# A change to a kernel

A Trainium2 kernel in Tile. Each change is traced through the code before it is run; then its result is given, and at the end why.

## The inputs

From the reference program:

~~~python
D_MODEL = 1024
BATCH = 1
SEQ = 512
DEPTH = 1
DEC_BATCH = 8
DEC_SEQ = 4
PAST_LEN = 4096
PAGE_SIZE = 128
D_RNN = D_MODEL
N_LRU_BLOCKS = 8
LRU_BLOCK = D_RNN // N_LRU_BLOCKS
CONV_LRU = 4
LRU_C = 8.0
N_HEADS = 8
N_KV = 2
HEAD_DIM = D_MODEL // N_HEADS
WINDOW = 128
N_BUCKETS = 32
MAX_EXACT = N_BUCKETS // 2
MAX_DISTANCE = 128
D_FF = 4 * D_MODEL
CONV_FF = 3
EPS = 1e-6
Q_COLS = N_HEADS * HEAD_DIM
KV_COLS = N_KV * HEAD_DIM
IN_COLS = D_RNN + Q_COLS + 2 * KV_COLS + 2 * D_MODEL
kernel_name = "hawk_swa_sink_convffn_step"
_drawn_inputs = setup_inputs
def setup_inputs(seed: int = 0) -> dict:
    key = jax.random.key(seed)
    ks = jax.random.split(key, 32)
    nrm = lambda k, shape, s: s * jax.random.normal(k, shape, jnp.float32)
    u = jax.random.uniform(ks[20], (DEPTH, D_RNN), jnp.float32, 0.9, 0.999)
    sa = u ** (1.0 / LRU_C)
    return {
        "x_prompt": nrm(ks[0], (BATCH, SEQ, D_MODEL), 1.0),
        "x_sample": nrm(ks[1], (DEC_BATCH, DEC_SEQ, D_MODEL), 1.0),
        "state_lru_h": nrm(ks[2], (DEPTH, DEC_BATCH, D_RNN), 0.5),
        "state_lru_conv": nrm(ks[3], (DEPTH, DEC_BATCH, CONV_LRU - 1, D_RNN), 1.0),
        "cache_win_k": nrm(ks[4], (DEPTH, DEC_BATCH, WINDOW, N_KV, HEAD_DIM), 1.0),
        "cache_win_v": nrm(ks[5], (DEPTH, DEC_BATCH, WINDOW, N_KV, HEAD_DIM), 1.0),
        "state_ffn_conv": nrm(ks[6], (DEPTH, DEC_BATCH, CONV_FF - 1, 2 * D_FF), 1.0),
        "norm_mix_pre": 1.0 + nrm(ks[7], (DEPTH, D_MODEL), 0.05),
        "norm_mix_post": 1.0 + nrm(ks[8], (DEPTH, D_MODEL), 0.05),
        "norm_ffn_pre": 1.0 + nrm(ks[9], (DEPTH, D_MODEL), 0.05),
        "norm_ffn_post": 1.0 + nrm(ks[10], (DEPTH, D_MODEL), 0.05),
        "w_in": nrm(ks[11], (DEPTH, D_MODEL, IN_COLS), D_MODEL ** -0.5),
        "conv_lru_w": nrm(ks[12], (DEPTH, CONV_LRU, D_RNN), CONV_LRU ** -0.5),
        "conv_lru_b": nrm(ks[13], (DEPTH, D_RNN), 0.01),
        "lru_wr": nrm(ks[14], (DEPTH, N_LRU_BLOCKS, LRU_BLOCK, LRU_BLOCK), LRU_BLOCK ** -0.5),
        "lru_br": nrm(ks[15], (DEPTH, D_RNN), 0.1),
        "lru_wi": nrm(ks[16], (DEPTH, N_LRU_BLOCKS, LRU_BLOCK, LRU_BLOCK), LRU_BLOCK ** -0.5),
        "lru_bi": nrm(ks[17], (DEPTH, D_RNN), 0.1),
        "lru_lambda": jnp.log(sa) - jnp.log1p(-sa),
        "w_lru_o": nrm(ks[18], (DEPTH, D_RNN, D_MODEL), D_RNN ** -0.5),
        "w_attn_o": nrm(ks[19], (DEPTH, Q_COLS, D_MODEL), Q_COLS ** -0.5),
        "w_out": nrm(ks[21], (DEPTH, D_MODEL, D_MODEL), D_MODEL ** -0.5),
        "attn_sink": nrm(ks[22], (DEPTH, N_HEADS), 1.0),
        "rel_bias": nrm(ks[23], (N_BUCKETS, N_HEADS), 0.5),
        "w_up": nrm(ks[24], (DEPTH, D_MODEL, 2 * D_FF), D_MODEL ** -0.5),
        "ffn_conv_w": nrm(ks[25], (DEPTH, CONV_FF, 2 * D_FF), CONV_FF ** -0.5),
        "ffn_conv_b": nrm(ks[26], (DEPTH, 2 * D_FF), 0.01),
        "w_down": nrm(ks[27], (DEPTH, D_FF, D_MODEL), D_FF ** -0.5),
    }
def setup_inputs(seed=0):
    import zlib
    import numpy as np
    out = dict(_drawn_inputs(seed))
    spreads = {}
    factors = {'ffn_conv_b': 6.958}
    for name, (base, spread) in spreads.items():
        noise = np.random.default_rng([zlib.crc32(name.encode()), seed]).standard_normal(out[name].shape)
        drawn = base * np.exp(spread * noise) if base else spread * noise
        out[name] = __import__('jax').numpy.asarray(drawn.astype(out[name].dtype))
    for name, factor in factors.items():
        out[name] = (out[name] * factor).astype(out[name].dtype)
    return out
~~~

## The kernel

This version passes the check below. Parts that the changes do not touch are left out, as marked.

~~~python
import math
from contextlib import ExitStack
import numpy as np
import concourse.bass as bass
import concourse.tile as tile
from concourse import mybir
from concourse.masks import make_identity
from concourse._compat import with_exitstack
F32 = mybir.dt.float32
F32R = mybir.dt.float32r
AF = mybir.ActivationFunctionType
ALU = mybir.AluOpType
AX = mybir.AxisListType
P = 128
D = 1024
KD = D // P
SEQ = 512
DB = 8
DT = 4
NS = DB * DT
NT = SEQ + NS
HALF = ((0, 256), (256, NT))
HALF2 = ((0, 272), (272, NT))
HN = 272
BP = SEQ - HN
NH = 8
NKV = 2
HD = 128
WIN = 128
NBK = 32
# ... lines 31 to 33 left out
NEG = -1.0e30
EPS = 1e-6
SCALE = HD ** -0.5
SKEY = 2 * WIN + NKV * NS
# ... lines 38 to 59 left out
FB = (1.0,)
LASTS = 4
HELD = 5
TY = 1
TX = 4
DNS = 5
LAST_PLACES = {29: ('p3', 'p1', 'a22'), 30: ('p3', 'p1', 'a22'), 31: ('p1', 'a22')}
FIRST = 5
# ... lines 68 to 74 stand in the diff
def _bucket(d):
    n = np.maximum(d, 0)
    nf = np.maximum(n, 1).astype(np.float32)
    large = 16 + (np.log(nf / np.float32(16)) / np.float32(math.log(8.0)) * np.float32(16)).astype(np.int32)
    return np.where(n < 16, n, np.minimum(large, NBK - 1))
def _shape_constants():
    t = np.arange(WIN)
    ohp = np.zeros((NBK, WIN), np.float32)
    ohp[_bucket(WIN - 1 - t), t] = 1.0
    ohs = np.zeros((DT, NBK, SKEY), np.float32)
    msk = np.full((2, DB // 2, NH, DT, SKEY), NEG, np.float32)
    for tq in range(DT):
        for kv in range(NKV):
            hs = slice(4 * kv, 4 * kv + 4)
            for j in range(WIN):
                dd = tq + WIN - j
                if 0 <= dd < WIN:
                    ohs[tq, _bucket(np.array(dd)), kv * WIN + j] = 1.0
                    msk[:, :, hs, tq, kv * WIN + j] = 0.0
            for b in range(DB):
                for tk in range(DT):
                    dd = tq - tk
                    if 0 <= dd < WIN:
                        col = 2 * WIN + kv * NS + b * DT + tk
                        ohs[tq, _bucket(np.array(dd)), col] = 1.0
                        msk[b // 4, b % 4, hs, tq, col] = 0.0
    hsel = np.zeros((NH, DB // 2, NH, DT), np.float32)
    for h in range(NH):
        hsel[h, :, h, :] = 1.0
    return {
        "c_ohp": ohp,
        "c_ohs": ohs.reshape(DT * NBK, SKEY),
        "c_msk": msk.reshape(2, P, SKEY),
        "c_hsel": hsel.reshape(NH, P),
    }
@with_exitstack
def hawk_step(ctx, tc, I, O):
    nc = tc.nc
    act, dve, pool, pe = nc.scalar, nc.vector, nc.gpsimd, nc.tensor
    keep = ctx.enter_context(tc.tile_pool(name="const", bufs=1))
# ... lines 115 to 117 left out
    rp = ctx.enter_context(tc.tile_pool(name="raw", bufs=RAW_BUFS))
# ... lines 119 to 124 left out
    cp = mixer.enter_context(tc.tile_pool(name="mixer_const", bufs=1))
    mixer.enter_context(tc.manual_schedule(engines={act.engine, dve.engine, pool.engine}))
    def S(name, dt=F32):
        return sp.tile([P, SLOT], dt, tag="s", name=name)
    def T(name, dt=F32):
        return tp.tile([P, FLAT + 4], dt, tag="t", name=name)
    def RAW(name):
        return rp.tile([P, D], F32, tag="raw", name=name)
    def PM(name):
        return psm.tile([P, 512], F32, tag="mm", name=name)
    def PX(name):
        return psx.tile([P, 512], F32, tag="aux", name=name)
    def SM(name, shape, tag="sm"):
        return smp.tile(shape, F32, tag=tag, name=name)
    def f32(ap):
        return ap.bitcast(F32)
    def mm(out, l, r, start, stop):
        pe.matmul(out, l, r, start=start, stop=stop)
    def sub(out, a, b):
        dve.tensor_tensor(out=out, in0=a, in1=b, op=ALU.subtract)
    def mul(out, a, b):
        dve.tensor_tensor(out=out, in0=a, in1=b, op=ALU.mult)
    def add(out, a, b):
# ... lines 148 to 154 stand in the diff
    def sides():
        for e in sorted((e for e in side if e[0] <= now[0]), key=lambda e: e[:2]):
            try:
                e[0] = now[0] + (next(e[2]) or 1)
            except StopIteration:
                side.remove(e)
    def tick(target=0, dt=1):
        now[0] += dt
# ... lines 163 to 171 stand in the diff
            f()
        last.clear()
# ... lines 174 to 183 stand in the diff
    def wsrc(key):
        kind = key[0]
        if kind in ("wr", "wi"):
            return I["lru_" + kind][0, 4 * key[1]:4 * key[1] + 4].rearrange("n c d -> c n d")
        w = {"in": w_in, "lo": I["w_lru_o"][0], "ao": I["w_attn_o"][0], "out": I["w_out"][0]}[kind]
        c = key[-1]
        return w[:, c * P:(c + 1) * P].rearrange("(k p) n -> p k n", p=P)
    qkv_order = (16, 18, 8, 9, 10, 11, 17, 19, 12, 13, 14, 15)
    order = [("in", c) for c in qkv_order]
    order += [("in", c) for c in range(8)]
    order += [("in", 28 + c) for c in range(5)] + [("wg", 0)] + [("in", 28 + c) for c in range(5, 8)]
    order += [("ao", c) for c in range(8)] + [("wg", 1)]
    order += [("in", 20 + c) for c in range(8)]
    order += [("lo", c) for c in range(8)]
    order += [("out", c) for c in range(8)]
    wpos = {k: i for i, k in enumerate(order)}
    in_slots = {("out", c) for c in range(3, 8)} | {("in", c) for c in qkv_order[3:FIRST]}
    wraw, wunits, wnext = {}, {}, [0]
    def wname(i):
        return "_".join(str(z) for z in order[i])
    def wload(i):
        key = order[i]
        raw = wraw[i] = rp.tile([P, KD, P], F32, tag="raw", name="raw_" + wname(i))
        if key[0] == "wg":
            for z, nme in enumerate(("lru_wr", "lru_wi")):
                nc.sync.dma_start(out=raw[:, 4 * z:4 * z + 4, :],
                                  in_=I[nme][0, 4 * key[1]:4 * key[1] + 4].rearrange("n c d -> c n d"))
        else:
            nc.sync.dma_start(out=raw, in_=wsrc(key))
    def wclaim(target):
        target = min(target, 2 * len(order))
        for i in range(len(wraw), min(len(order), (target + 1) // 2 + 2)):
            if target:
                wload(i)
# ... lines 218 to 224 stand in the diff
            if order[i] in in_slots:
                t_ = S(f"w{x}{u}_{wname(i)}", F32R)[:, 0:512]
                t_ = t_.rearrange("p (k n) -> p k n", k=4)
            else:
# ... lines 229 to 235 stand in the diff
        (eng or dve).tensor_tensor(out=hl[1], in0=raw, in1=f32(hl[0]), op=ALU.subtract)
    def upto(key, a, look):
        return 2 * (wpos[key] + look) + a + 1
    class Full:
        def __init__(self, name, half=HALF):
            self.name, self.half, self.t = name, half, {}
        def alloc(self, k):
            new = S if k or self.name not in APART else (lambda nm, dt: cp.tile([P, SLOT], dt, name=nm))
            self.t[k] = (new(f"{self.name}H{k}", F32R), new(f"{self.name}L{k}", F32R))
            return self.t[k]
        def get(self, k, a, j):
            lo, hi = self.half[a]
            return self.t[k][j][:, lo:hi]
    class Pairs:
        half = HALF2
        def __init__(self, name):
            self.name, self.t = name, {}
        def get(self, k, a, j):
# ... lines 254 to 259 stand in the diff
            wh, wl = (wunits[2 * wpos[key] + k // 4][j][:, k % 4, :] for j in range(2))
            xh, xl = X.get(k, a, 0), X.get(k, a, 1)
            mm(ps[:, :n], wh, xh, k == 0, False)
            mm(ps[:, :n], wh, xl, False, False)
            mm(ps[:, :n], wl, xh, False, k == KD - 1)
    def step(key, X, a, done, target=None, look=2, quick=False):
        first_ = key == order[0] and a == 0
        ps = first_ps if first_ else PM("pm" + "_".join(str(z) for z in key) + f"_{a}")
        if first_:
            pass
        elif quick:
            mmhalf(ps, key, X, a, range(4))
            now[0] += 0.5
# ... lines 273 to 282 stand in the diff
    TOK = [(i * P, P, xp[i * P:(i + 1) * P, :]) for i in range(4)] + [(SEQ, NS, xs)]
    rows_a = cp.tile([32, P], F32, name="rows_a")
    act.dma_start(out=rows_a[0:8, :], in_=I["norm_mix_pre"].rearrange("o (k p) -> (o k) p", p=P))
    warm = keep.tile([P, 1], F32, name="warm")
    act.activation(warm, epst, AF.Sqrt)
    xt = {}
    def xload(i, halves=(0, 1)):
        t0, n, src = TOK[i]
        for z in halves:
            xt[i, z] = S(f"x{i}_{z}")
            nc.sync.dma_start(out=xt[i, z][:n, 0:512], in_=src[:, 512 * z:512 * z + 512])
    raw0 = wraw[0] = rp.tile([P, KD, P], F32, tag="raw", name="raw_" + wname(0))
    for z in range(2):
        xload(0, (z,))
# ... lines 297 to 310 stand in the diff
        nc.sync.dma_start(out=rows_a[r:r + 8, :], in_=I[nme].rearrange("o (k p) -> (o k) p", p=P))
    pv = keep.tile([P, 96], F32, name="pv")
# ... lines 313 to 319 stand in the diff
    for z in range(KEEP):
        dummy(z)
    G_PRE, G_POST, G_FPRE, G_FPOST, C_W, C_B, C_BR, C_BI, C_LAM = 0, 8, 16, 24, 32, 64, 72, 80, 88
    def newton_rstd(r, v, s_, sq):
        act.activation(s_, sq, AF.Sqrt, scale=1.0 / D, bias=epst)
        dve.tensor_scalar(v, sq, 1.0 / D, EPS, ALU.mult, ALU.add)
        dve.reciprocal(r, s_)
        mul(s_, r, r)
        stt(s_, s_, -0.5, v, ALU.mult, ALU.mult)
        stt(r, s_, 1.5, r, ALU.add, ALU.mult)
    h = Full("h")
    for k in range(KD):
        h.alloc(k)
    ss = cp.tile([P, 4, 5], F32, name="ss")
    dve.memset(ss, 1.0)
    def xsquare(i, z, on_act):
        n = TOK[i][1]
        j_, x_, o_ = T(f"jk{i}_{z}")[:n, 0:512], xt[i, z][:n, 0:512], ss[:n, z, i:i + 1]
        if on_act:
            act.activation(j_, x_, AF.Square, accum_out=o_)
        else:
            dve.scalar_tensor_tensor(out=j_, in0=x_, scalar=1.0, in1=x_, op0=ALU.mult, op1=ALU.mult, accum_out=o_)
    def xsquares(i):
        xsquare(i, 0, True)
        xsquare(i, 1, False)
# ... lines 345 to 351 left out
    def hsplit(k, a, ps):
        g = pv[:, G_PRE + k:G_PRE + k + 1]
        act.activation(h.get(k, a, 0), ps, AF.Copy, scale=g)
        stt(h.get(k, a, 1), ps, g, f32(h.get(k, a, 0)), ALU.mult, ALU.subtract)
    xsquare(0, 0, True)
    xsquare(1, 0, False)
    act.copy(pv[:, 0:8], ps0[:, 0:8])
    u0, u1 = wclaim(2)
    first_ps = PM("pm_first")
    def first_mm(k, i0, i1, start=False, stop=False):
        mm(first_ps[:, :256], wunits[k // 4][i0][:, k % 4, :], h.get(k, 0, i1), start, stop)
    ps_ta = []
    def turn_a(z):
        for kk in (2 * z, 2 * z + 1):
# ... lines 366 to 388 stand in the diff
    def keep_a(k):
        act.copy(xn[k][:, 0:256], ps_ta[k // 2][:, k % 2 * 256:k % 2 * 256 + 256])
    def keep_b(k, ps):
        (dve.tensor_copy if k % 4 > 1 else act.copy)(xn[k][:, 256:NT], ps[:, :288])
    def put_away():
# ... lines 394 to 400 stand in the diff
            ps = PX(f"ps_tb{k}")
            for i in (2, 3, 4):
                t0, n, _ = TOK[i]
                pe.transpose(ps[:, t0 - 256:t0 - 256 + n], xtile(i, k), ident[:n, :n])
            tb.append(ps)
            last.append(lambda k=k, ps=ps: hsplit(k, 1, ps[:, :288]))
        last.extend(lambda k=k, ps=tb[k]: keep_b(k, ps) for k in ks)
    def roots(i0, i1):
        dg = T(f"dg_{i0}")
        t0 = TOK[i0][0]
        spans = [(TOK[i][0] - t0, TOK[i][1], i) for i in range(i0, i1)]
        n = spans[-1][0] + spans[-1][1]
        last.append(lambda: xrstd(i0, i1))
        for o, w, i in spans:
# ... lines 415 to 425 stand in the diff
        last.extend(lambda k=k: keep_a(k) for k in range(6))
        yield
        turn_b(range(4))
        last.extend(lambda k=k: keep_a(k) for k in (6, 7))
        yield
        turn_b(range(4, KD))
        last.extend(lambda i=i: xsquares(i) for i in (3, 4))
        yield
        yield from roots(2, 5)
        dve.tensor_scalar(rq, ss[:, 1, 0:4], SCALE, None, ALU.mult)
    rows_b = cp.tile([64, P], F32, name="rows_b")
    nc.sync.dma_start(out=rows_b[0:32, :], in_=I["conv_lru_w"].rearrange("o t (k p) -> (o t k) p", p=P))
    for r, nme in ((32, "conv_lru_b"), (40, "lru_br"), (48, "lru_bi"), (56, "lru_lambda")):
        nc.sync.dma_start(out=rows_b[r:r + 8, :], in_=I[nme].rearrange("o (k p) -> (o k) p", p=P))
    fv = keep.tile([P, 256], F32, name="fv")
    rows_f = cp.tile([P, 2, P], F32, name="rows_f")
    fw = I["ffn_conv_w"].rearrange("o t (k p) -> (o t k) p", p=P)
    nc.sync.dma_start(out=rows_f[:, 0, :], in_=fw[0:128, :])
    nc.sync.dma_start(out=rows_f[0:64, 1, :], in_=fw[128:192, :])
    nc.sync.dma_start(out=rows_f[64:128, 1, :], in_=I["ffn_conv_b"].rearrange("o (k p) -> (o k) p", p=P))
    cc = cp.tile([P, 8], F32, name="cc")
    cneg = cp.tile([P, 8], F32, name="cneg")
    la = cp.tile([P, 8], F32, name="la")
    lz = cp.tile([P, 8], F32, name="lz")
    lz2 = cp.tile([P, 8], F32, name="lz2")
    st_rows = [S(f"st_rows{z}") for z in range(2)]
    for z, t_ in enumerate(st_rows):
        zs = slice(512 * z, 512 * z + 512)
        nc.sync.dma_start(out=t_[0:24, 0:512], in_=I["state_lru_conv"][0, :, :, zs].rearrange("b i d -> (b i) d"))
        nc.sync.dma_start(out=t_[24:32, 0:512], in_=I["state_lru_h"][0, :, zs])
    stT = cp.tile([P, KD, 32], F32, name="stT")
    def params():
        ps = PX("ps_rows")
        pe.transpose(ps[:, 0:32], rows_a[:, :], ident[:32, :32])
        pe.transpose(ps[:, 32:96], rows_b[:, :], ident[:64, :64])
        pe.transpose(ps[:, 128:256], rows_f[:, 0, :], ident)
        pe.transpose(ps[:, 256:384], rows_f[:, 1, :], ident)
        px = PX("ps_st")
        for k in range(KD):
            pe.transpose(px[:, k * 32:(k + 1) * 32], st_rows[k // 4][:32, (k % 4) * P:(k % 4 + 1) * P], ident[:32, :32])
# ... lines 466 to 468 left out
        dve.tensor_copy(stT, px[:, 0:256].rearrange("p (k r) -> p k r", k=KD))
# ... lines 470 to 472 left out
        act.activation(la, la, AF.Exp, scale=-1.0)
# ... lines 474 to 476 left out
        pmul = lambda o, x, y: pool.tensor_tensor(out=o, in0=x, in1=y, op=ALU.mult)
        pmul(lz, lz, la)
        pmul(lz2, lz, lz)
        pool.tensor_scalar(cc, lz2, 1.0 / 17.0, 1.0 / 15.0, ALU.mult, ALU.add)
# ... lines 481 to 484 left out
        pool.tensor_scalar(la, lam, -1.0, 0.0, ALU.mult, ALU.max)
        pool.tensor_scalar(cc, cc, 2.0, None, ALU.mult)
        pool.tensor_tensor(out=cc, in0=cc, in1=la, op=ALU.add)
        pool.tensor_scalar(cneg, cc, -8.0, None, ALU.mult)
        pool.tensor_scalar(cc, cc, 8.0, None, ALU.mult)
        yield
    sinkb = cp.tile([P, NH], F32, name="sinkb")
    nc.sync.dma_start(out=sinkb, in_=I["attn_sink"].partition_broadcast(P))
    sink8 = cp.tile([NH, 1], F32, name="sink8")
    nc.sync.dma_start(out=sink8, in_=I["attn_sink"].rearrange("o h -> h o"))
    hsel = cp.tile([NH, P], F32, name="hsel")
    nc.sync.dma_start(out=hsel, in_=I["c_hsel"])
    sinkr = cp.tile([P, 1], F32, name="sinkr")
    lt = cp.tile([P, DB // 2, NH, DT], F32, name="lt")
    pool.memset(lt, 0.0)
    rel4 = cp.tile([P, NH], F32, name="rel4")
    for t in range(DT):
        nc.sync.dma_start(out=rel4[32 * t:32 * t + 32, :], in_=I["rel_bias"])
    biasS = cp.tile([P, 2, SKEY], F32, name="biasS")
# ... lines 504 to 517 stand in the diff
            for b in range(DB // 2):
                pool.tensor_copy(lt[32 * t:32 * t + 32, b, :, t], rel4[32 * t:32 * t + 32, :])
        ohs = T("ohs")[:, 0:SKEY]
        nc.sync.dma_start(out=ohs, in_=I["c_ohs"])
        mk = []
        for g in range(2):
            m_ = T(f"mk{g}")[:, 0:SKEY]
            nc.sync.dma_start(out=m_, in_=I["c_msk"][g])
            mk.append(m_)
        yield 2
        ps = PX("ps_bs")
        mm(ps[:, 0:SKEY], lt.rearrange("p b h t -> p (b h t)"), ohs, True, True)
        mm(ps[:, 384:385], hsel, sink8, True, True)
# ... lines 531 to 535 left out
    def load_rep(hp):
        r = rscr[2 * hp:2 * hp + 2, :]
        pool.dma_start(out=rrep[hp], in_=bass.AP(r.tensor, r.offset, [[3 * WIN, 2], [0, P], [1, 3 * WIN]]))
    def load_btab(hp):
        bt = S(f"btab{hp}")[:, 0:512].rearrange("p (h j) -> p h j", h=2)
        src = rrep[hp][:, :, :]
        a = bass.AP(src.tensor, src.offset + WIN - 1, [[3 * WIN - 1, P], [3 * WIN * P, 2], [1, 2 * WIN]])
        pool.dma_start(out=bt, in_=a)
        btab[hp] = bt
    def cache_shift():
        for src, dst in (("cache_win_k", "s_win_k"), ("cache_win_v", "s_win_v")):
            act.dma_start(out=O[dst][0, :, 0:WIN - DT, :, :].rearrange("b j k d -> b (j k d)"),
                           in_=I[src][0, :, DT:WIN, :, :].rearrange("b j k d -> b (j k d)"))
        yield
    qs = cp.tile([P, DB, NH, DT], F32, name="qs")
    kn = cp.tile([P, NKV, NS], F32, name="kn")
    vn = cp.tile([P, NKV, NS], F32, name="vn")
    Q, K, V, A = Full("q"), Full("k"), Full("v"), Full("a")
    def split_ps(X, k, a, ps, extra=()):
        n = HALF[a][1] - HALF[a][0]
        act.activation(X.get(k, a, 0), ps[:, :n], AF.Copy)
        for dst, src in extra:
            act.copy(dst, src)
        sub(X.get(k, a, 1), ps[:, :n], f32(X.get(k, a, 0)))
    def scaled(dst, ps, a):
        lo, hi = HALF[a]
        mul(dst, ps[:, :hi - lo], rep[:, lo:hi])
# ... lines 563 to 568 left out
    def k_out(kv, kt):
        px = PX(f"pk{kv}")
        pe.transpose(px[:, 0:P], kt, ident)
# ... lines 572 to 576 left out
    def k_done(kv, a, ps):
        t = T(f"ks{kv}_{a}")
        scaled(t[:, 0:HALF[a][1] - HALF[a][0]], ps, a)
        if a == 0:
            K.alloc(kv)
            last.append(lambda: split_ps(K, kv, a, t))
        else:
            kt = SM(f"klast{kv}", [P, P])
            last.append(lambda: split_ps(K, kv, a, t, [(kn[:, kv, :], t[:, 256:288]), (kt, t[:, 128:256])]))
            start_at(now[0] + 2, k_out(kv, kt))
    vtmp = {}
    def v_tok(kv, v):
        px = PX(f"pv{kv}")
        for n in range(4):
            pe.transpose(px[:, n * P:(n + 1) * P], v[:, n * P:(n + 1) * P], ident)
        yield
        vh, vl = V.alloc(kv)
        act.activation(vh[:, 0:512], px, AF.Copy)
# ... lines 595 to 599 left out
    def v_done(kv, a, ps):
        lo, hi = HALF[a]
        if a == 0:
            vtmp[kv] = T(f"v{kv}")
        v = vtmp[kv]
        scaled(v[:, lo:hi], ps, a)
        if a == 1:
            act.copy(vn[:, kv, :], v[:, SEQ:NT])
            start_at(now[0] + 1, v_tok(kv, v))
    def softmax_a(s3, nh, sink, nm):
        st = SM("st_" + nm, [P, 6, 2], "st")
        mx, ng, sm, dn, ex = (st[:, z, :nh] for z in range(5))
        dve.tensor_reduce(mx, s3, AX.X, ALU.max)
        dve.tensor_tensor(out=mx, in0=mx, in1=sink, op=ALU.max)
        dve.tensor_scalar(ng, mx, -1.0, None, ALU.mult)
        sub(dn, sink, mx)
        for j in range(nh):
            act.activation(s3[:, j, :], s3[:, j, :], AF.Exp, bias=ng[:, j:j + 1], accum_out=sm[:, j:j + 1])
        act.activation(ex, dn, AF.Exp)
        return sm, ex
    def softmax_b(s3, nh, sm, ex):
# ... lines 621 to 627 stand in the diff
            mul(qs[:, :, hd, :], qs[:, :, hd, :], r)
        yield
    pvps = {}
    def attn_unit(hp, n):
        kv, np_ = hp // 2, n // 2
        nk = 1 if n == 0 else 2
        w = nk * P
        k0 = (n + 1) * P - w
        kh, kl = (K.t[kv][j][:, k0:k0 + w] for j in range(2))
        ps = PX(f"psc{hp}_{n}")
        for j in range(2):
            qh, ql = (Q.t[2 * hp + j][z][:, n * P:(n + 1) * P] for z in range(2))
            o = ps[:, j * w:(j + 1) * w]
            mm(o, qh, kh, True, False)
            mm(o, ql, kh, False, False)
            mm(o, qh, kl, False, True)
        yield
        s = T(f"s{hp}_{n}")
        s3 = s[:, 0:2 * w].rearrange("p (h j) -> p h j", h=2)
        stt(s3, ps[:, 0:2 * w].rearrange("p (h j) -> p h j", h=2), rq[:, n:n + 1], btab[hp][:, :, 2 * WIN - w:2 * WIN],
            ALU.mult, ALU.add)
        se = softmax_a(s3, 2, sinkb[:, 2 * hp:2 * hp + 2], f"{hp}_{n}")
        yield
        softmax_b(s3, 2, *se)
        yield
        pt = PX(f"pt{hp}_{n}")
        for ch in range(nk):
            for j in range(2):
                pe.transpose(pt[:, (2 * ch + j) * P:(2 * ch + j + 1) * P], s3[:, j, ch * P:(ch + 1) * P], ident)
        yield
        tH, tL = T(f"tH{hp}_{n}", F32R), T(f"tL{hp}_{n}", F32R)
        act.activation(tH[:, 0:2 * w], pt[:, 0:2 * w], AF.Copy)
        sub(tL[:, 0:2 * w], pt[:, 0:2 * w], f32(tH[:, 0:2 * w]))
        yield
        if n % 2 == 0:
            pvps[hp] = PX(f"pvp{hp}_{np_}")
        pvp = pvps[hp]
        o = pvp[:, (n % 2) * 256:(n % 2 + 1) * 256]
        for ch in range(nk):
            vh, vl = (V.t[kv][z][:, k0 + ch * P:k0 + (ch + 1) * P] for z in range(2))
            th, tl = (x[:, ch * 256:(ch + 1) * 256] for x in (tH, tL))
            mm(o, vh, th, ch == 0, False)
            mm(o, vl, th, False, False)
            mm(o, vh, tl, False, ch == nk - 1)
        if n % 2 == 1:
            yield
            for j in range(2):
                hd = 2 * hp + j
# ... lines 676 to 678 left out
                oh, ol = (A.get(hd, 0, z) if np_ == 0 else A.t[hd][z][:, 256:512] for z in range(2))
                oh, ol = (x.rearrange("p (n q) -> p n q", n=2) for x in (oh, ol))
                act.activation(oh, src, AF.Copy)
                sub(ol, src, f32(oh))
    vnt = cp.tile([NKV * NS, HD], F32, name="vnt")
    pso = [None]
    def sample_rows():
        px = PX("pkn")
        pe.transpose(px[:64, 0:P], kn.rearrange("p k n -> p (k n)"), ident)
        pe.transpose(px[:64, P:2 * P], vn.rearrange("p k n -> p (k n)"), ident)
# ... lines 689 to 692 left out
        for t_, dst in ((knt, "s_win_k"), (vnt, "s_win_v")):
# ... lines 694 to 696 left out
    def sample_attn(g):
# ... lines 698 to 705 left out
        for half in range(2):
# ... lines 707 to 713 left out
        for half in range(2):
            kt = S(f"kcT{g}{half}")
            act.activation(kt[:, 0:512], pxs[half], AF.Copy)
            kcT.append(kt)
        yield
        ps = PX(f"pss{g}")
        qg = qs[:, 4 * g:4 * g + 4, :, :].rearrange("p b h t -> p (b h t)")
        mm(ps[:, 2 * WIN:SKEY], qg, kn.rearrange("p k n -> p (k n)"), True, True)
        for b in range(4):
            mm(ps[32 * b:32 * b + 32, 0:2 * WIN], qs[:, 4 * g + b, :, :].rearrange("p h t -> p (h t)"),
               kcT[b // 2][:, (b % 2) * 256:(b % 2) * 256 + 256], True, True)
        yield
        s = T(f"ss{g}")
        stt(s[:, 0:SKEY], ps[:, 0:SKEY], SCALE, biasS[:, g, :], ALU.mult, ALU.add)
        s3 = s[:, 0:SKEY].rearrange("p (o j) -> p o j", o=1)
        se = softmax_a(s3, 1, sinkr, f"smp{g}")
        yield
        softmax_b(s3, 1, *se)
        yield
        px = PX(f"pst{g}")
        pe.transpose(px[:, 0:P], s[:, 0:P], ident)
        pe.transpose(px[:, P:2 * P], s[:, P:2 * P], ident)
        pe.transpose(px[:64, 2 * P:3 * P], s[:, 2 * P:SKEY], ident)
        yield
        pt = T(f"spt{g}")
        dve.tensor_copy(pt[:, 0:2 * P], px[:, 0:2 * P])
        dve.tensor_copy(pt[:64, 2 * P:3 * P], px[:64, 2 * P:3 * P])
        po = PX(f"pso{g}")
        mm(po[:, 0:HD], pt[:64, 2 * P:3 * P], vnt, True, False)
        for kv in range(NKV):
            for b in range(4):
                mm(po[32 * b:32 * b + 32, 0:HD], pt[:, kv * P + 32 * b:kv * P + 32 * b + 32],
                   vraw[:, b, kv * HD:(kv + 1) * HD], False, kv == NKV - 1)
        yield
        so = T(f"so{g}")[:, 0:HD]
        dve.tensor_copy(so, po[:, 0:HD])
        yield
        px = PX(f"psot{g}")
        pe.transpose(px[:, 0:P], so, ident)
        yield
        ov = px[:, 0:P].rearrange("p (b h t) -> p b h t", b=4, h=NH)
        for hd in range(NH):
            oh, ol = (A.t[hd][z][:, SEQ + 16 * g:SEQ + 16 * g + 16].rearrange("p (b t) -> p b t", b=4)
                      for z in range(2))
            act.activation(oh, ov[:, :, hd, :], AF.Copy)
            sub(ol, ov[:, :, hd, :], f32(oh))
    stage = cp.tile([P, KD, 36], F32, name="stage")
    L = Full("l", HALF2)
    xrt, xc, rg, lt_t = {}, {}, {}, {}
    def xr_done(c, a, ps):
        if a == 0:
            xr = xrt[c] = T(f"xr{c}")
            pool.memset(xr[:, 0:3], 0.0)
            pool.tensor_copy(xr[:, SEQ + 3:SEQ + 3 + 7 * DB].rearrange("p (b i) -> p b i", b=DB)[:, :, 0:3],
                             stT[:, c, 0:24].rearrange("p (b i) -> p b i", b=DB))
            scaled(xr[:, 3:259], ps, 0)
            return
        xr = xrt[c]
        smpv = xr[:, SEQ + 3:SEQ + 3 + 7 * DB].rearrange("p (b i) -> p b i", b=DB)
        mul(xr[:, 259:515], ps[:, 0:256], rep[:, 256:512])
        mul(smpv[:, :, 3:7], ps[:, 256:288].rearrange("p (b t) -> p b t", b=DB),
            rep[:, SEQ:NT].rearrange("p (b t) -> p b t", b=DB))
# ... lines 776 to 782 stand in the diff
        for t in range(1, 4):
            wv = pv[:, C_W + 8 * t + c:C_W + 8 * t + c + 1]
            stt(xc[c][:, 0:FLAT], xr[:, t:t + FLAT], wv, xc[c][:, 0:FLAT], ALU.mult, ALU.add)
        pool.tensor_copy(stage[:, c, 0:3], xr[:, SEQ:SEQ + 3])
        pool.tensor_copy(stage[:, c, 3:27].rearrange("p (b i) -> p b i", b=DB), smpv[:, :, 4:7])
    def gates(c):
        xH, xL = T(f"xcH{c}", F32R), T(f"xcL{c}", F32R)
        act.activation(xH[:, 0:FLAT], xc[c][:, 0:FLAT], AF.Copy)
        sub(xL[:, 0:FLAT], xc[c][:, 0:FLAT], f32(xH[:, 0:FLAT]))
        rg[c] = cp.tile([P, SLOT], F32, name=f"rg{c}") if c < RG_APART else S(f"rg{c}")
        yield
        pss = []
        for z in range(2):
            wh, wl = (wunits[2 * wpos["wg", c // 4] + z][j][:, c % 4, :] for j in range(2))
            for a in range(2):
                f0 = slice(a * (FLAT // 2), (a + 1) * (FLAT // 2))
                ps = PX(f"pg{z}{a}_{c}")
                o = ps[:, :FLAT // 2]
                mm(o, wh, xH[:, f0], True, False)
                mm(o, wh, xL[:, f0], False, False)
                mm(o, wl, xH[:, f0], False, True)
                pss.append(ps)
        yield
        ig = T(f"ig{c}")
        for z, bcol, dst in ((0, C_BR, rg[c]), (1, C_BI, ig)):
# ... lines 808 to 813 stand in the diff
        t1 = lt_t[c] = T(f"lt{c}")[:, 0:FLAT]
        act.activation(r_t := T(f"th{c}")[:, 0:FLAT], r, AF.Tanh, scale=cc[:, c:c + 1])
        act.activation(r, r, AF.Exp, scale=cneg[:, c:c + 1])
        a2 = t1
        pool.tensor_tensor(out=a2, in0=r, in1=r, op=ALU.mult)
        yield
        stt(t1, a2, 1.0, r_t, ALU.add, ALU.mult)
        dve.tensor_scalar(t1, t1, 0.0, None, ALU.max)
        pool.memset(t1[:, 0:1], 1.0)
    def lru_scan(c):
        r, t1, ix = rg[c], lt_t[c], xc[c]
        act.activation(t1, t1, AF.Sqrt)
        pool.tensor_tensor(out=ix[:, 0:FLAT], in0=ix[:, 0:FLAT], in1=t1, op=ALU.mult)
# ... lines 827 to 830 left out
        hs = T(f"hs{c}")
        dve.tensor_tensor_scan(hs[:, 0:FLAT], r[:, 0:FLAT], ix[:, 0:FLAT], 0.0, ALU.mult, ALU.add)
# ... lines 833 to 835 left out
        oh, ol = (x[:, SEQ:NT].rearrange("p (b t) -> p b t", b=DB) for x in (lh, ll))
        act.activation(lh[:, 0:SEQ], hs[:, 0:SEQ], AF.Copy)
        act.activation(oh, hv[:, :, 0:4], AF.Copy)
# ... lines 839 to 842 left out
    def lru_states():
        o_t = rp.tile([36, D], F32, tag="raw", name="lru_rows")
        for hf in range(2):
            px = PX(f"plr{hf}")
            for j in range(4):
                pe.transpose(px[:36, j * P:(j + 1) * P], stage[:, 4 * hf + j, :], ident)
            yield
            dve.tensor_copy(o_t[:, hf * 512:(hf + 1) * 512], px[:36, :])
        pool.dma_start(out=O["p_lru_conv"][0, 0], in_=o_t[0:3, :])
        pool.dma_start(out=O["s_lru_conv"][0].rearrange("b i d -> (b i) d"), in_=o_t[3:27, :])
        pool.dma_start(out=O["p_lru_h"][0], in_=o_t[27:28, :])
        pool.dma_start(out=O["s_lru_h"][0], in_=o_t[28:36, :])
        yield
    def once(f, *args):
        f(*args)
# ... lines 858 to 869 stand in the diff
    start_at(19, sample_rows())
    start_at(SAMPLE[0] - 4, scale_qs())
    for g in range(2):
        start_at(SAMPLE[g] - 3, sample_attn(g))
    for c in range(8):
        start_at(GATES[c], gates(c))
        start_at(EXPS[c], lru_exp(c))
        start_at(SCANS[c], lru_scan(c))
    handlers = {16: (k_done, 0), 17: (k_done, 1), 18: (v_done, 0), 19: (v_done, 1)}
    for hd in range(NH):
# ... lines 880 to 883 left out
    for z, c in enumerate(qkv_order[:FIRST]):
        step(("in", c), h, 0, in_done(c), target=2 * z + 4 if z + 2 <= FIRST else 2 * FIRST)
    for z, c in enumerate(qkv_order[:FIRST]):
        step(("in", c), h, 1, in_done(c), target=2 * FIRST + (0, 2, 4, 6, 6)[z])
    for c in qkv_order[FIRST:]:
# ... lines 889 to 891 left out
        for a in range(2):
            step(("in", c), h, a, lambda a, ps, c=c: xr_done(c, a, ps))
    sg, gl = {}, {}
    def gate_done(dst, c, name, raw):
        def f(a, ps):
            lo, hi = HALF[a]
            if a == 0:
# ... lines 899 to 905 stand in the diff
    for c in range(8):
        raw = 42 + 2 * c < GATES[0] + 1
        for a in range(2):
            step(("in", 28 + c), h, a, gate_done(sg, c, "ga", raw), look=1 if now[0] + 1 >= GATES[0] else 2)
        if raw:
            start_at(GATES[0] + c + 1, once(gate_later, sg, c))
    def ao_done(c):
        def f(a, ps):
            lo, hi = HALF[a]
            mul(sg[c][:, lo:hi], sg[c][:, lo:hi], ps[:, :hi - lo])
        return f
    for c in range(8):
        for a in range(2):
            step(("ao", c), A, a, ao_done(c), look=1 if now[0] + 1 <= GATES[3] + 2 else 2)
    for c in range(8):
        raw = 75 + 2 * c > GATES[7] + 1 and c < 7
        for a in range(2):
            step(("in", 20 + c), h, a, gate_done(gl, c, "gl", raw), look=1 if now[0] + 1 <= GATES[7] + 2 else 2)
        if raw:
            start_at(SCANS[7] + c - 1, once(gate_later, gl, c))
    start_at(now[0] + 8, lru_states())
    x1 = [S(f"x1_{k}") for k in range(KD)]
    def x_again():
        for k in range(KD):
            nc.sync.dma_start(out=x1[k][:, 0:NT], in_=xdram[k])
        yield
    start_at(now[0] + 3, x_again())
    M = Pairs("m")
    def lo_done(c):
        def f(a, ps):
            lo, hi = HALF2[a]
            g = gl[c][:, lo:hi]
            mul(g, g, ps[:, :hi - lo])
            pool.tensor_tensor(out=g, in0=g, in1=sg[c][:, lo:hi], op=ALU.add)
            def split_m():
                act.activation(M.get(c, a, 0), g, AF.Copy)
                sub(M.get(c, a, 1), g, f32(M.get(c, a, 0)))
            late.append(split_m)
# ... lines 944 to 948 left out
    def stats(acc, nch, nm, more=None):
        ps = PX("pst_" + nm)
        for z in range(nch):
            mm(ps[:, z:z + 1], acc[:, z * P:(z + 1) * P], ones[:, 0:1], z == 0, more is None and z == nch - 1)
        for z in range(nch if more is not None else 0):
            mm(ps[:, z:z + 1], more[:, z * P:(z + 1) * P], ones[:, 0:1], False, z == nch - 1)
# ... lines 955 to 958 left out
    def diag(r, n, nm):
        dg = T("dg_" + nm)
        for z in range((n + P - 1) // P):
            w = min(P, n - z * P)
            dve.tensor_scalar(dg[:, z * P:z * P + w], ident[:, :w], r[:, z:z + 1], None, ALU.mult)
        return dg
    def spread(dg, n, nm):
        rep = PX("rep_" + nm)
        mm(rep[:, :n], ones, dg[:, :n], True, True)
# ... lines 968 to 1004 left out
    def norm_chain(a, acc):
# ... lines 1006 to 1008 left out
        with tc.high_priority(offset=HP):
            r = stats(acc, nch, f"m{a}")
            yield YS[a]
            dg = diag(r, n, f"m{a}")
        yield YA[a]
        with tc.high_priority(offset=HP):
            rep = spread(dg, n, f"m{a}")
# ... lines 1016 to 1043 left out
        with tc.high_priority(offset=HP):
            r = stats(acc2, nch, f"f{a}")
            yield YS[a]
            dg = diag(r, n, f"f{a}")
        yield YB[a]
        with tc.high_priority(offset=HP):
            rep = spread(dg, n, f"f{a}")
# ... lines 1051 to 1108 left out
        def f(a, ps):
            lo, hi = HALF2[a]
            n = hi - lo
            act.activation(mt[c][:, lo:hi], ps[:, :n], AF.Copy)
            sq_sum(acc, mt[c][:, lo:hi], n, c == 0, f"wo{a}_{c}")
        return f
    QL = 32 // CH - 1
# ... lines 1116 to 1144 left out
        if key[0] in "eq":
# ... lines 1146 to 1156 left out
        if key in raws:
# ... lines 1158 to 1172 left out
            raws[key] = raw = rp.tile([P, KD, P], F32, tag="raw", name=nm)
# ... lines 1174 to 1180 left out
        if key[0] in "eq":
# ... lines 1182 to 1202 left out
    def do_high(key):
        src, hl = source(key), []
# ... lines 1205 to 1213 left out
    def do_low(key):
        hl, src = usplit[key]
# ... lines 1216 to 1257 left out
    def product(ps, ws, nm, start, stop):
        for k in range(4):
            wh, wl = (ws[j][:, k, :] for j in range(2))
# ... lines 1261 to 1306 left out
    turn, todo = [0], {}
# ... lines 1308 to 1351 left out
        ps, e = pst.setdefault(p_, {}), e_.setdefault(p_, {})
# ... lines 1353 to 1394 left out
    def down(q, c, a, done):
        lo, hi = HALF[a]
        ps = PM(f"pmdn_{q}_{c}_{a}")
        for k in range(CH):
            wh, wl = (usplit["dl", k, c // 4][j][:, c % 4, :] if q == QL else usplit["dn", q, c][j][:, k, :]
# ... lines 1400 to 1406 left out
        def f(a, ps):
            lo, hi = HALF[a]
            if q == 0:
                if a == 0:
                    ft[c] = S(f"ft{c}")
                act.activation(ft[c][:, lo:hi], ps[:, :hi - lo], AF.Copy)
            else:
                add(ft[c][:, lo:hi], ft[c][:, lo:hi], ps[:, :hi - lo])
# ... lines 1415 to 1478 left out
    def finish_b(acc):
        lo, hi = HALF[1]
        n = hi - lo
        dg = diag(stats(acc, 3, "o1", sq7), n, "o1")
        yield FB[0]
        rep = spread(dg, n, "o1")
# ... lines 1485 to 1490 left out
    def rows_t(i):
        t0, nn, _ = TOK[i]
        dst = yp[t0:t0 + nn, :] if i < 4 else ys
# ... lines 1494 to 1503 left out
        def f(a, ps):
            lo, hi = HALF[a]
            n = hi - lo
            f_ = ft[c][:, lo:hi]
            add(f_, f_, ps[:, :n])
            if c < 7:
                sq_sum(acc, f_, n, c == 0, f"ft{a}_{c}")
            else:
                sq_sum(sq7, f_, n, True, "")
# ... lines 1513 to 1522 left out
    def tokens(i, kk):
        ps = PM(f"ptok{i}_{kk}")
        t = slice(i * P, (i + 1) * P)
        for k in range(CH):
            wh, wl = (usplit["dl", k, kk][j].rearrange("p k n -> p (k n)") for j in range(2))
# ... lines 1528 to 1549 left out
    def ends(z):
        ps = PM(f"pend{z}")
        o = ps[:, 0:256]
        for k in range(CH):
            wh, wl = (usplit["dl", k, 1][j].rearrange("p k n -> p (k n)")[:, 256 * z:256 * z + 256]
# ... lines 1555 to 1587 left out
        ps = tokens(i, kk)
# ... lines 1589 to 1632 left out
def kernel(**inputs):
# ... lines 1634 to 1636 left out
    arrays, I, O = {}, {}, {}
    for name in _INS:
        a = np.ascontiguousarray(inputs[name])
        arrays[f"in_{name}_dram"] = a
        I[name] = nc.dram_tensor(f"in_{name}_dram", a.shape, mybir.dt.from_np(a.dtype), kind="ExternalInput").ap()
    for name, a in _shape_constants().items():
        arrays[f"in_{name}_dram"] = a
        I[name] = nc.dram_tensor(f"in_{name}_dram", a.shape, mybir.dt.from_np(a.dtype), kind="ExternalInput").ap()
    for i, (name, shape) in enumerate(_OUTS):
        O[name] = nc.dram_tensor(f"out_{i}_dram", shape, F32, kind="ExternalOutput").ap()
# ... lines 1647 to 1650 left out
~~~

## The check

Each version is built for the chip and then run in the instruction-level simulator with its race detector on. The run must end, and the outputs must be finite and agree with the reference within bounds. A version can fail by a data race, a semaphore race, a deadlock, NaN or inf, wrong values, a read of memory that it has not written, or a refusal by the build. The simulator fills memory that was never written with NaN and refuses most reads of bytes that still belong to an earlier tile. Tile gives a tile its slot at its first write; tiles of one tag take their slots in the order in which the code first writes them, while other ready work may be reordered; a deadlock over slots is found when the kernel is built.

## Change 1, to the kernel above

~~~diff
--- before.py
+++ after.py
@@ -68,7 +68,8 @@
 ATTN = (8, 10, 12, 14, 16, 18, 20, 22, 24, 27, 30, 33, 36, 39, 42, 45)
 SAMPLE = (41, 46)
 WARM = 5
-KEEP = 2
+KEEP = 3
+FILL = 2
 GATES = (51, 53, 55, 57, 73, 74, 75, 76)
 EXPS = (58, 59, 60, 61, 78, 79, 80, 81)
 SCANS = (62, 63, 65, 67, 82, 83, 85, 86)
@@ -148,7 +149,7 @@
         dve.tensor_tensor(out=out, in0=a, in1=b, op=ALU.add)
     def stt(out, a, s_, b, op0, op1):
         dve.scalar_tensor_tensor(out=out, in0=a, scalar=s_, in1=b, op0=op0, op1=op1)
-    side, now, serial, late, last = [], [0], [0], [], []
+    side, now, serial, late, last, mids, after = [], [0], [0], [], [], [], []
     def start_at(t, gen):
         serial[0] += 1
         side.append([t, serial[0], gen])
@@ -163,9 +164,12 @@
         todo = late[:]
         late.clear()
         split = [wsplit_hi(u) for u in wclaim(target)]
-        sides()
         for f in todo:
             f()
+        sides()
+        for f in after:
+            f()
+        after.clear()
         for u in split:
             wsplit_lo(*u)
         for f in last:
@@ -174,10 +178,10 @@
     def flush():
         while side or late:
             tick()
+    ones = keep.tile([P, P], F32, name="ones")
+    pool.memset(ones, 1.0)
     ident = keep.tile([P, P], F32, name="ident")
     make_identity(nc, ident)
-    ones = keep.tile([P, P], F32, name="ones")
-    pool.memset(ones, 1.0)
     epst = keep.tile([P, 1], F32, name="epst")
     pool.memset(epst, EPS)
     w_in, w_up, w_dn = I["w_in"][0], I["w_up"][0], I["w_down"][0]
@@ -218,7 +222,7 @@
         got = list(range(wnext[0], target))
         wnext[0] = max(wnext[0], target)
         return got
-    def wsplit_hi(un):
+    def wsplit_hi(un, eng=None):
         i, u = un // 2, un % 2
         hl = []
         for x in "hl":
@@ -229,7 +233,10 @@
                 t_ = wp.tile([P, 4, P], F32R, tag="w", name=f"w{x}{u}_{wname(i)}")
             hl.append(t_)
         raw = wraw[i][:, 4 * u:4 * u + 4, :]
-        act.activation(hl[0], raw, AF.Copy)
+        if eng is None:
+            act.activation(hl[0], raw, AF.Copy)
+        else:
+            eng.tensor_copy(hl[0], raw)
         wunits[un] = hl
         return raw, hl
     def wsplit_lo(raw, hl, eng=None):
@@ -254,6 +261,17 @@
             if (k // 2, a) not in self.t:
                 self.t[k // 2, a] = [S(f"{self.name}{x}{k // 2}_{a}", F32R) for x in "HL"]
             return self.t[k // 2, a][j][:, (k % 2) * HN:(k % 2 + 1) * HN]
+    def mmhalf_low_last(ps, key, X, a):
+        wh, wl = ([wunits[2 * wpos[key] + k // 4][j][:, k % 4, :] for k in range(KD)] for j in range(2))
+        n = X.half[a][1] - X.half[a][0]
+        for k in range(KD):
+            mm(ps[:, :n], wh[k], X.get(k, a, 0), k == 0, False)
+            mm(ps[:, :n], wh[k], X.get(k, a, 1), False, False)
+        for f in mids:
+            f()
+        mids.clear()
+        for k in range(KD):
+            mm(ps[:, :n], wl[k], X.get(k, a, 0), False, k == KD - 1)
     def mmhalf(ps, key, X, a, ks=range(KD)):
         n = X.half[a][1] - X.half[a][0]
         for k in ks:
@@ -273,10 +291,14 @@
             sides()
             mmhalf(ps, key, X, a, range(4, 8))
             done(a, ps)
+        elif len(wunits) <= 2 * FIRST and a == 0 and key in order[1:3]:
+            mmhalf_low_last(ps, key, X, a)
         else:
             mmhalf(ps, key, X, a)
         tick(upto(key, a, look) if target is None else target, 0.5 if quick else 1)
-        if not quick:
+        if first_:
+            after.append(lambda: mids.append(lambda: done(a, ps)))
+        elif not quick:
             (last if len(wunits) <= 2 * FIRST and a == 0 else late).append(lambda: done(a, ps))
     xp = I["x_prompt"][0]
     xs = I["x_sample"].rearrange("b t d -> (b t) d")
@@ -297,14 +319,14 @@
         xload(1, (z,))
         nc.sync.dma_start(out=raw0[:, 4 * z:4 * z + 4, :], in_=wsrc(order[0])[:, 4 * z:4 * z + 4, :])
     wload(1)
+    relx = cp.tile([NBK, NH], F32, name="relx")
+    nc.sync.dma_start(out=relx, in_=I["rel_bias"])
+    ohp = T("ohp")[:NBK, 0:WIN]
+    nc.sync.dma_start(out=ohp, in_=I["c_ohp"])
     xload(2)
     wload(2)
     xload(3)
     xload(4)
-    relx = cp.tile([NBK, NH], F32, name="relx")
-    nc.sync.dma_start(out=relx, in_=I["rel_bias"])
-    ohp = T("ohp")[:NBK, 0:WIN]
-    nc.sync.dma_start(out=ohp, in_=I["c_ohp"])
     wload(3)
     wload(4)
     for r, nme in ((8, "norm_mix_post"), (16, "norm_ffn_pre"), (24, "norm_ffn_post")):
@@ -313,7 +335,7 @@
     pw = PM("ps_warm")
     ps0 = PX("ps_rows_a0")
     def dummy(z):
-        mm(pw[:, (z % 4) * P:(z % 4 + 1) * P], ones, ident, True, True)
+        mm(pw[:, (z % 4) * P:(z % 4 + 1) * P], ones, ones, True, True)
     for z in range(WARM):
         dummy(z)
     pe.transpose(ps0[:, 0:8], rows_a[0:8, :], ident[0:8, 0:8])
@@ -366,23 +388,29 @@
             ps_ta.append(PX(f"ps_ta{kk}"))
             for q in range(4):
                 pe.transpose(ps_ta[-1][:, q * P:(q + 1) * P], xtile(q % 2, 2 * kk + q // 2), ident)
+    def first_low(z):
+        for k in range(4 * z, 4 * z + 4):
+            first_mm(k, 1, 0, stop=k == KD - 1)
     turn_a(0)
+    for z in range(FILL):
+        dummy(z)
     ks = (0, 2, 1, 3, 4, 6, 5, 7)
     for q, k in enumerate(ks):
-        if q == 4:
-            xsquare(1, 1, False)
-            wsplit_lo(*wsplit_hi(u1), eng=pool)
+        if q in (0, 4):
+            raw, hl = wsplit_hi((u0, u1)[q // 4], eng=dve)
         hsplit(k, 0, ps_ta[k // 2][:, k % 2 * 256:k % 2 * 256 + 256])
-        if q == 0:
-            wsplit_lo(*wsplit_hi(u0), eng=pool)
+        if q in (0, 4):
+            wsplit_lo(raw, hl, eng=pool)
         first_mm(k, 0, 0, start=q == 0)
-        if q:
+        if q not in (0, 4):
             first_mm(ks[q - 1], 0, 1)
-        if q == 2:
+        if q == 3:
+            first_mm(k, 0, 1)
+            first_low(0)
             turn_a(1)
     first_mm(ks[-1], 0, 1)
-    for k in range(KD):
-        first_mm(k, 1, 0, stop=k == KD - 1)
+    first_low(1)
+    xsquare(1, 1, False)
     xn = [S(f"xn{k}") for k in range(KD)]
     xdram = drp.tile([KD, P, NT], F32, name="xdram")
     tb = []
@@ -394,7 +422,7 @@
         for k in range(KD):
             pool.dma_start(out=xdram[k], in_=xn[k][:, 0:NT])
             yield
-    rep = S("rep")
+    rep = cp.tile([P, NT], F32, name="rep")
     rq = cp.tile([P, 4], F32, name="rq")
     def turn_b(ks):
         for k in ks:
@@ -415,11 +443,16 @@
             last.append(lambda o=o, w=w, i=i: dve.tensor_scalar(dg[:, o:o + w], ident[:, :w], ss[:, 1, i:i + 1], None,
                                                                 ALU.mult))
         yield
-        ps = PX(f"ps_rep{i0}")
-        mm(ps[:, 0:n], ones, dg[:, 0:n], True, True)
-        act.copy(rep[:, t0:t0 + n], ps[:, 0:n])
+        def spread_roots():
+            ps = PX(f"ps_rep{i0}")
+            mm(ps[:, 0:n], ones, dg[:, 0:n], True, True)
+            act.copy(rep[:, t0:t0 + n], ps[:, 0:n])
+        if i0:
+            spread_roots()
+        else:
+            mids.insert(0, spread_roots)
     def norms():
-        last.append(lambda: xsquare(0, 1, True))
+        xsquare(0, 1, True)
         yield from roots(0, 2)
         last.append(lambda: xsquares(2))
         yield
@@ -504,14 +537,14 @@
     rscr = drp.tile([NH, 3 * WIN], F32, name="rscr")
     rrep = [drp.tile([2, P, 3 * WIN], F32, name=f"rrep{hp}") for hp in range(4)]
     btab = {}
+    rvec = T("rvec")[:NH, 0:3 * WIN]
     def attn_tables():
+        pool.memset(rvec, NEG)
+        yield
         ps = PX("ps_ohp")
         mm(ps[:NH, 0:WIN], relx, ohp, True, True)
-        rvec = T("rvec")[:NH, 0:3 * WIN]
-        pool.memset(rvec, NEG)
-        yield
-        dve.tensor_copy(rvec[:, WIN:2 * WIN], ps[:NH, 0:WIN])
-        pool.dma_start(out=rscr, in_=rvec)
+        mids.append(lambda: dve.tensor_copy(rvec[:, WIN:2 * WIN], ps[:NH, 0:WIN]))
+        mids.append(lambda: pool.dma_start(out=rscr, in_=rvec))
         yield
     def sample_tables():
         for t in range(DT):
@@ -621,7 +654,7 @@
         add(sm, sm, ex)
         dve.reciprocal(sm, sm)
         for j in range(nh):
-            dve.tensor_scalar(s3[:, j, :], s3[:, j, :], sm[:, j:j + 1], None, ALU.mult)
+            after.append(lambda j=j: act.activation(s3[:, j, :], s3[:, j, :], AF.Copy, scale=sm[:, j:j + 1]))
     def scale_qs():
         r = rep[:, SEQ:NT].rearrange("p (b t) -> p b t", b=DB)
         for hd in range(NH):
@@ -776,7 +809,7 @@
         xc[c] = S(f"xc{c}")
         act.activation(xc[c][:, 0:FLAT], xr[:, 0:FLAT], AF.Identity, bias=pv[:, C_B + c:C_B + c + 1],
                        scale=pv[:, C_W + c:C_W + c + 1])
-        late.append(lambda: xr_taps(c))
+        after.append(lambda: xr_taps(c))
     def xr_taps(c):
         xr = xrt[c]
         smpv = xr[:, SEQ + 3:SEQ + 3 + 7 * DB].rearrange("p (b i) -> p b i", b=DB)
@@ -808,6 +841,7 @@
             for a in range(2):
                 f0 = slice(a * (FLAT // 2), (a + 1) * (FLAT // 2))
                 act.activation(dst[:, f0], pss[2 * z + a][:, :FLAT // 2], AF.Sigmoid, bias=pv[:, bcol + c:bcol + c + 1])
+        yield
         mul(xc[c][:, 0:FLAT], ig[:, 0:FLAT], xc[c][:, 0:FLAT])
     def lru_exp(c):
         r = rg[c][:, 0:FLAT]
@@ -858,12 +892,12 @@
         yield
     start_at(1, norms())
     start_at(13, put_away())
-    start_at(3, attn_tables())
+    start_at(1, attn_tables())
     start_at(9, params())
     start_at(14, cache_shift())
     for hp in range(4):
-        start_at((4, 6, 13, 20)[hp], once(load_rep, hp))
-        start_at((5, 10, 17, 26)[hp], once(load_btab, hp))
+        start_at((2, 4, 11, 18)[hp], once(load_rep, hp))
+        start_at((3, 8, 15, 24)[hp], once(load_btab, hp))
     start_at(12, sample_tables())
     for u, (hp, n) in enumerate((hp, n) for hp in range(4) for n in range(4)):
         start_at(ATTN[u], attn_unit(hp, n))
@@ -899,7 +933,7 @@
                 dst[c] = S(f"{name}{c}")
             scaled(dst[c][:, lo:hi], ps, a)
             if a == 1 and not raw:
-                gate_later(dst, c)
+                start_at(now[0] + 1, once(gate_later, dst, c))
         return f
     def gate_later(dst, c):
         act.activation(dst[c][:, 0:NT], dst[c][:, 0:NT], AF.Sigmoid)
~~~

### Trace

1. The diff in order.
   - Constants: `KEEP` 3, new `FILL` 2.
   - New lists `mids` and `after`. `tick` now runs `todo`, then `sides()`, then `after`, then the low splits, then `last`.
   - `ones` is set before `ident`.
   - `wsplit_hi` takes an engine.
   - `mmhalf_low_last` is new: 16 matmuls, then `mids`, then 8 low matmuls. `step` uses it for `order[1:3]`, and the first step's `done` goes through `after` into `mids`.
   - The `relx` and `ohp` loads move up. Dummies multiply `ones` by `ones`.
   - The first product is reordered, its high splits go to VectorE, and `xsquare(1, 1)` moves later.
   - `rep` leaves tag "s" for its own [P, 544] tile.
   - `roots(0, 2)` puts `spread_roots` in `mids`; `norms` squares at once.
   - `attn_tables` does its memset first, then the matmul, and its copy and DMA go into `mids`.
   - The softmax scaling moves to ScalarE through `after`. `xr_taps` uses `after`. `gates` gains a yield.
   - Starts: `attn_tables` 3 to 1, `load_rep` (4, 6, 13, 20) to (2, 4, 11, 18), `load_btab` to (3, 8, 15, 24).
   - `gate_later` is delayed by one tick.

2. Start-up. `pool.memset(ones, 1.0)` precedes the dummies, so `mm(..., ones, ones, True, True)` reads written bytes. `FILL` dummies write `pw`, columns 0 to 255, before the first write of `pm_first`. `first_ps` is only named earlier, and a slot is taken at first write. These close.

3. First product. Order `ks = (0, 2, 1, 3, 4, 6, 5, 7)`.
   - q=0: split of u0, `hsplit(0)`, low split on GpSimd (SBUF operands only, legal), `first_mm(0, 0, 0, start)`.
   - q=1: k=2 high, then k=0 low of h. q=2: k=1, then 2. q=3: k=3, then 1, then `first_mm(3, 0, 1)`, then `first_low(0)` for k 0 to 3.
   - q=4: k=4 high only, since 3 is already done. q=5: 6, then 4. q=6: 5, then 6. q=7: 7, then 5. Afterwards 7 low, then `first_low(1)` with stop at k=7.
   - Each of the 24 products occurs once, with one start on the first issued. The Trainium skill's PSUM page has that matmul clear the bits and later ones add. The sum is complete.

4. The ticks by hand, with `now` starting at 0.
   - Step 1 (key 16) calls `tick`, so now=1. `norms` squares and enters `roots(0, 2)`, which queues the root and `dg` in `last`. `attn_tables` runs `pool.memset(rvec, NEG)` and yields. The step then does `after.append(...)`, after its tick.
   - Step 2 (key 18) runs `mmhalf_low_last` with `mids` empty. Its tick gives now=2.
   - In that tick `sides()` resumes `norms`, which does `mids.insert(0, spread_roots)`, and `attn_tables`, which issues the `ps_ohp` matmul and appends the copy and the DMA to `mids`. `after` then appends `done` of step 1.
   - Step 3 (key 8) runs `mids` in its middle: spread, copy, DMA, `done`.

5. Does `done` of step 1 read `rep` before it is written? `k_done(0, 0)` calls `scaled`, which reads `rep[:, 0:256]`; `spread_roots` stands at index 0 of `mids`, ahead of it, and writes those 256 columns. Step 2's `done` sits in `last` and runs in tick 3, later still. Closed.

6. PSUM slots. Tag "mm" now holds `pm_first`, step 2's tile and step 3's tile at once, where two sufficed before. The pool sizes are in left-out lines, so this stays open but is not evidence of a fault. Tag "aux": four `ps_ta` tiles are live, `ps_ohp` is a fifth, and `ps_rep0` comes next. Should it need `ps_ohp`'s slot, the releasing reader is the VectorE copy of `rvec`, which depends only on the `ps_ohp` matmul and the memset, and nothing ahead of it on VectorE needs `rep`. No cycle there.

7. The table chain through DRAM: who writes `rscr` before it is read? The only writer is `mids.append(lambda: pool.dma_start(out=rscr, in_=rvec))`, which executes in the middle of step 3. The first reader is `load_rep(0)`, `pool.dma_start(out=rrep[hp], in_=bass.AP(r.tensor, r.offset, ...))`, registered with start 2. `sides()` selects every entry with `e[0] <= now[0]`. At now=2 the entry [2, serial, ...] qualifies, and `once` calls `f(*args)` on its first `next`.

8. Is anything able to push that read past step 3? `load_rep` contains no deferral into `mids`, `last` or `after`. Its serial is above that of `attn_tables`, so in tick 2 it follows the `ps_ohp` matmul and the two appends, but an append issues nothing. The sequence is therefore: tick 2 issues the read of `rscr[0:2]`; step 3 then issues the first write of `rscr`.
   - In the earlier code, `attn_tables` at 3 did its copy and DMA directly in tick 4, and `load_rep(0)` at 4 followed in the same pass. Both starts moved by two, but the write moved further, into `mids`.
   - `load_rep(1)` at tick 4 comes after step 3 and reads written rows. Only hp=0 is early.

9. Consequence. The dependency tracker orders accesses in the order traced, so no edge makes the read wait for a later write; the write would instead be ordered behind the read. `rscr` is a fresh DRAM tile with no earlier write. The read meets bytes that were never written, and a tile without a slot. `rrep[0]` and then `btab[0]` at tick 3 would carry them into the scores of heads 0 and 1.

10. Remaining places.
   - Softmax: `after` runs in the same tick as the `sides()` that filled it, and `pe.transpose` of `s3` comes one yield later, so the scaling precedes it. `act.activation(..., AF.Copy, scale=sm[...])` takes a [P, 1] operand.
   - `xr_done` runs in `todo`, and its taps follow in `after` of the same tick.
   - `scaled` writes both halves of a gate before the delayed `gate_later`. The extra yield in `gates` puts the multiplication one tick later; for c=0 that is tick 54, before `SCANS[0]` = 62, and for c=7 tick 79, before 86.
   - `rep` in its own pool grows SBUF by 2176 bytes, while tag "s" loses a user.

11. Weighing. The early read of `rscr` by `load_rep(0)` is fixed by the traced order and holds on every schedule; the "mm" slot count is only possible trouble. The expected failure is a read of memory not yet written, with a builder refusal or NaN as less likely faces of the same fault.

Verdict before the run: it reads memory that it has not written, or goes out of bounds (chance of passing: 5 in 100).

### Result

The version produced NaN or inf.

~~~text
NonfiniteError: rscr_296 has 98304 nan elements, 100%
~~~

## Trying a fix

Step 8 found this fault. In tick 2 `load_rep(0)` reads two rows of 384 floats of `rscr`, each repeated over 128 partitions: 2 * 128 * 384 = 98304, all NaN. Its read must be traced after the DMA in `mids` of step 3; start 3 is the first tick that guarantees it.

~~~diff
--- before.py
+++ after.py
@@ -897,5 +897,5 @@
     start_at(14, cache_shift())
     for hp in range(4):
-        start_at((2, 4, 11, 18)[hp], once(load_rep, hp))
+        start_at((3, 4, 11, 18)[hp], once(load_rep, hp))
         start_at((3, 8, 15, 24)[hp], once(load_btab, hp))
     start_at(12, sample_tables())
~~~

The third step empties `mids` before its own tick sets `now` to 3, so the write of `rscr` is traced before the read. `load_btab(0)` also starts at 3 but has the higher serial, so it follows `load_rep(0)` and keeps its place among the tag "s" tiles. The build already accepted those slots. The new risk is a GpSimd queue waiting on this DMA chain, or a later fault hidden by the early NaN; both look small. Chance of passing: 88 in 100.

The patched version read memory that it had not written, or went out of bounds.

~~~text
RuntimeError: Attempt to read data for sbuf tensor rep_256 (id: 61) accessed memory that's uninitialized
~~~

### A second try, on top of the first

The first fault is gone: `rscr` no longer appears, and a second fault that it hid now shows. The message names `rep_256`, the tile of `rep = cp.tile([P, NT], ...)`. Its columns 256 to 543 are written by `spread_roots` of `roots(2, 5)`, which `norms` reaches in the `sides()` of tick 7. Step 6 is the first with a = 1; its `done` goes into `late` after tick 6 and runs in the `todo` of tick 7, where `k_done(0, 1)` reads `rep[:, 256:544]`. The change moved `for f in todo` ahead of `sides()`, so that read is now traced before its write. The write has to precede that `done`. Queued in `late` from `sides()` of tick 6, it does, after the `dg` work in `last`; the new order in `tick` stays.

~~~diff
--- before.py
+++ after.py
@@ -443,5 +443,4 @@
             last.append(lambda o=o, w=w, i=i: dve.tensor_scalar(dg[:, o:o + w], ident[:, :w], ss[:, 1, i:i + 1], None,
                                                                 ALU.mult))
-        yield
         def spread_roots():
             ps = PX(f"ps_rep{i0}")
@@ -449,6 +448,7 @@
             act.copy(rep[:, t0:t0 + n], ps[:, 0:n])
         if i0:
-            spread_roots()
-        else:
+            late.append(spread_roots)
+        yield
+        if not i0:
             mids.insert(0, spread_roots)
     def norms():
~~~

Tick 6 has already cleared `late` when `sides()` appends `spread_roots`, and step 6 appends its `done` afterwards, so tick 7 traces the write first. The diagonal tile is complete, as `last` of tick 6 fills it. `roots(0, 2)` keeps its timing, and the "aux" order stays, since no printed entry takes a slot earlier in tick 7. The other printed late readers find their inputs from earlier ticks; left-out ones remain the main risk. Chance of passing: 84 in 100.

The patched version passed the check.

The run confirms both repairs together in the simulator; the patched version was not run on a chip. The patch cures both faults: each write is now traced ahead of its first reader, and no check is touched. It gives up one tick of the earlier start of `load_rep(0)`, and the spread of `roots(2, 5)` now runs ahead of the other `late` work. The printed lines show no further place to mend. That the left-out late readers are safe was not shown line by line, but the check passed with them.

## Why change 1 failed

A reader must be issued after its writer, because an edge is drawn only from an access traced earlier. Before the change, `attn_tables` issued its DMA directly in tick 4, with a lower serial than `load_rep(0)`, so the table was written first.

The second fault is the same rule inside `tick`. With `sides()` ahead of `todo`, a generator's write was seen by the deferred `done` of the same tick. Once `todo` goes first, whatever it reads has to be traced before that loop starts or stand ahead of it in `late`.

A chip would be harmed too: it would put whatever the DRAM held into `rrep[0]` and the bias tables of heads 0 and 1, without an error (not run).

The trace in hindsight. The cause of the first message was reached: step 7 found the writer and the start-2 reader, and step 8 ruled out any deferral of that read. The run showed the fault as NaN, which step 11 had ranked a "less likely" face of it.

The second fault was missed. Step 1 noted that `todo` now precedes `sides()`, but step 5 followed `rep` only for columns 0 to 255, and step 10 did not ask who writes the rest before the first a = 1 `done`.

Step 9's "a tile without a slot" was no fault of its own here: the program was built and the simulator read memory named `rscr_296`. Step 10 is false in "`rep` in its own pool": `rep` is a tile of its own in `cp`, the pool that also holds `rows_a`, `ss` and `rq`. The ticks of step 4 and the 24 products of step 3 hold.

Step 6 rested on left-out pool sizes. The results settle that the build accepts the "mm" and "aux" use. The patched version still holds three "mm" tiles at the third step.

To carry over. When a write is moved from a scheduled generator into a deferred list such as `mids`, or the order in which a tick runs its lists is changed, find the step that empties each list and compare it with the tick of every reader, for every part of the tile, since shifting the writer's and reader's start by the same amount does not by itself keep their order.
